# A change to a kernel

A Trainium2 kernel in Tile. Each change is traced through the code before it is run; then its result is given, and at the end why.

## The inputs

From the reference program:

~~~python
D_MODEL = 1024
BATCH = 1
SEQ = 512
DEPTH = 2
GRID_W = 64
CTX_LEN = 256
N_MOD = 9
D_FF = 2816
DEEPNORM_ALPHA = (2.0 * DEPTH) ** 0.25
DEEPNORM_BETA = (8.0 * DEPTH) ** -0.25
LN_EPS = 1e-6
GLA_HEADS = 4
GLA_DK = 32
GLA_DV = 64
GLA_GATE_RANK = 16
GLA_GATE_TAU = 16.0
GLA_CHUNK = 64
GLA_W = GLA_HEADS * GLA_DV
SWA_Q_HEADS = 8
SWA_KV_HEADS = 2
SWA_HEAD_DIM = 64
SWA_WINDOW = 128
SWA_BLOCK = 128
SWA_W = SWA_Q_HEADS * SWA_HEAD_DIM
ROPE_BASE = 10000.0
RWKV_HEADS = 4
RWKV_N = 64
RWKV_DECAY_RANK = 64
RWKV_A_RANK = 64
RWKV_GATE_RANK = 128
RWKV_GN_EPS = 64e-5
RWKV_W = RWKV_HEADS * RWKV_N
RWKV_SIZES = (RWKV_W, RWKV_W, RWKV_W, RWKV_DECAY_RANK, RWKV_DECAY_RANK,
              RWKV_A_RANK, RWKV_A_RANK, RWKV_GATE_RANK)
RWKV_IN = 3 * RWKV_W + 2 * RWKV_DECAY_RANK + 2 * RWKV_A_RANK + RWKV_GATE_RANK
D_IN = (2 * GLA_HEADS * GLA_DK + 2 * GLA_W + 2 * GLA_GATE_RANK
        + SWA_W + 2 * SWA_KV_HEADS * SWA_HEAD_DIM + RWKV_IN)
~~~

The reference program's inputs, by name, type and shape:

~~~text
x: float32 [1, 512, 1024]
c: float32 [1, 1024]
ctx: float32 [1, 256, 1024]
c_ctx: float32 [1024]
w_ada: float32 [2, 1024, 9216]
b_ada: float32 [2, 9216]
ffn1_wg: float32 [2, 1024, 2816]
ffn1_wu: float32 [2, 1024, 2816]
ffn1_wd: float32 [2, 2816, 1024]
ffn2_wg: float32 [2, 1024, 2816]
ffn2_wu: float32 [2, 1024, 2816]
ffn2_wd: float32 [2, 2816, 1024]
ln_g: float32 [2, 3, 1024]
ln_b: float32 [2, 3, 1024]
w_in: float32 [2, 1024, 2720]
w_out: float32 [2, 1024, 1024]
gla_gate_up: float32 [2, 2, 16, 128]
gla_gate_bias: float32 [2, 2, 128]
gla_norm_g: float32 [2, 256]
swa_sink: float32 [2, 8]
rwkv_mu: float32 [2, 1152]
rwkv_w0: float32 [2, 2, 256]
rwkv_w_up: float32 [2, 2, 64, 256]
rwkv_a0: float32 [2, 2, 256]
rwkv_a_up: float32 [2, 2, 64, 256]
rwkv_g_up: float32 [2, 128, 256]
rwkv_k_k: float32 [2, 256]
rwkv_k_a: float32 [2, 256]
rwkv_r_k: float32 [2, 4, 64]
rwkv_gn_g: float32 [2, 256]
rwkv_gn_b: float32 [2, 256]
~~~

## The kernel

This version passes the check below. Parts that the changes do not touch are left out, as marked.

~~~python
import math
from contextlib import ExitStack
import numpy as np
import concourse.bass as bass
import concourse.tile as tile
from concourse import mybir
F32 = mybir.dt.float32
F32R = mybir.dt.float32r
U32 = mybir.dt.uint32
AF = mybir.ActivationFunctionType
ALU = mybir.AluOpType
PSUM = bass.MemoryType.PSUM
DRAM = bass.MemoryType.DRAM
P = 128
D = 1024
KT = D // P
NX = 512
NC = 256
NT = NX + NC
DEPTH = 2
DFF = 2816
FT = DFF // P
GROUPS = (0, 4, 8, 12, 16, 19, 22)
GMAX = 5
NMOD = 9
ALPHA = (2.0 * DEPTH) ** 0.25
LN_EPS = 1e-6
GN_EPS = 64e-5
C0 = math.exp(-0.5)
TAU = 16.0
NEG = -1.0e30
V_BADA = 0
V_LNG = 72
V_LNB = 96
V_GB = 120
V_NG = 122
V_MU = 124
V_W0 = 133
V_A0 = 137
V_KK = 141
V_KA = 143
V_RK = 145
V_GG = 147
V_GNB = 149
V_SINK = 151
NV = 159
T_RW = 0
T_GQ = 9
T_GK = 10
T_GV = 11
T_GG = 13
T_GZ = 15
T_SQ = 16
T_SK = 20
T_SV = 21
NIN = 22
class Stream:
    def __init__(self, name, idx, n, side):
        self.name, self.idx, self.n, self.side = name, idx, n, side
        self.nb, self.nch, self.nseg = n // P, n // 32, n // 256
X = Stream("x", 0, NX, "left")
C = Stream("c", 1, NC, "right")
def _consts():
# ... lines 64 to 100 left out
    c["i16"] = np.tile(np.eye(16, dtype=f)[None], (P, 1, 1))
# ... lines 102 to 105 left out
    for lv in range(5):
# ... lines 107 to 137 left out
CONSTS = _consts()
class K:
    def __init__(self, ctx, tc, ins, out):
        self.ctx, self.tc, self.nc, self.ins, self.out = ctx, tc, tc.nc, ins, out
    def pool(self, es, name, side=None, bufs=1):
        return es.enter_context(self.tc.tile_pool(name=name, bufs=bufs, side=side))
    def setup(self):
# ... lines 145 to 147 left out
        self.stp = self.pool(ctx, "stp")
        self.open_psum(1, 2, 1)
        self.dp = ctx.enter_context(tc.tile_pool(name="dp", bufs=1, space=DRAM))
        X.up = self.pool(ctx, "upx")
        self.ces = ExitStack()
        C.up = self.pool(self.ces, "upc", "right")
        cc = self.cp.tile([P, KT, 2], F32, name="cc")
        nc.scalar.dma_start(cc, self.ins["cc"])
        self.sc = self.cp.tile([P, KT, 32], F32, name="sc")
# ... lines 157 to 161 left out
        for l in range(DEPTH):
            v = self.cp.tile([P, NV], F32, name=f"vec{l}")
            nc.scalar.dma_start(v, self.ins["vec"][l])
            self.vec.append(v)
            self.ms.append([self.cp.tile([P, KT, 2], F32, name=f"ms{l}_{i}") for i in range(NMOD)])
            d = self.cp.tile([P, 22], F32, name=f"dv{l}")
# ... lines 168 to 173 left out
        self.eps = self.cp.tile([P, 2], F32, name="eps")
# ... lines 175 to 178 left out
        self.im1 = {s.name: [self.dp.tile([16, 4160], F32, name=f"im1{s.name}{i}") for i in range(2)] for s in (X, C)}
        self.im2 = {s.name: [self.dp.tile([16, 4160], F32, name=f"im2{s.name}{i}") for i in range(2)] for s in (X, C)}
        self.nbatch = 0
        self.spill = {(s.name, l): self.dp.tile([P, KT, s.n], F32, name=f"spill{s.name}{l}")
                      for s in (X, C) for l in range(DEPTH)}
    def load_consts(self, pool, names):
        for n in names:
            t = pool.tile(list(CONSTS[n].shape), F32, name=f"c_{n}")
            self.nc.scalar.dma_start(t, self.ins[f"c_{n}"])
            self.c[n] = t
    def open_psum(self, ln, mm, mi):
        self.pes = ExitStack()
        self.nbank = {"ln": ln, "mm": mm, "mi": mi}
        self.pm = self.psum_pool(self.pes, f"pm{mm}")
    def psum_pool(self, es, name):
        return es.enter_context(self.tc.tile_pool(name=name, bufs=1, space=PSUM))
    def pln(self, name):
        return self.pm.tile([P, 512], F32, name=name, tag="ln", bufs=self.nbank["ln"])
    def pmm(self, name):
        return self.pm.tile([P, 512], F32, name=name, tag="mm", bufs=self.nbank["mm"])
    def weights(self, es, s, raw, n):
        self.wpool["f"] = (self.pool(es, f"wf{s.name}{len(self.wnames)}", s.side), raw, n)
        self.wnames.append(0)
    def dump(self, name, t, n):
        pass
    def mark(self, name):
        pass
    def ada_chunk(self, l, ch):
        nc = self.nc
        ps = self.pln(f"ada{l}_{ch}")
        for qt in range(4):
            w = self.wpool["f"][0].tile([P, 2, 256], F32, name=f"wa{l}_{ch}_{qt}", tag="wada", bufs=3)
# ... lines 211 to 216 left out
        r = self.wpool["f"][0].tile([P, 256], F32, name=f"adr{l}_{ch}", tag="adr", bufs=1)
# ... lines 218 to 226 left out
    def ada_some(self, n):
        self.credit += n
        while self.credit >= 1 and self.pending:
            self.credit -= 1
            self.ada_chunk(*self.pending.pop(0))
    def ada_need(self, l, i):
        while any(x[0] < l or (x[0] == l and x[1] // 4 <= i) for x in self.pending):
            self.ada_chunk(*self.pending.pop(0))
    def load_split(self, ap, k0, n, name, lane):
        nc = self.nc
        wp, nr, nw = self.wpool[lane]
        raw = wp.tile([P, 4, P], F32, name=f"r_{name}", tag="raw", bufs=nr)
        nc.sync.dma_start(raw[:, :n], ap[:, k0:k0 + n])
        hi = wp.tile([P, 4, P], F32R, name=f"h_{name}", tag="whi", bufs=nw)
        lo = wp.tile([P, 4, P], F32R, name=f"l_{name}", tag="wlo", bufs=nw)
        nc.scalar.activation(hi[:, :n], raw[:, :n], AF.Copy)
        self.nsplit += 1
        e = nc.vector if self.nsplit % 2 else nc.gpsimd
        e.tensor_tensor(lo[:, :n], raw[:, :n], hi[:, :n].bitcast(F32), ALU.subtract)
        return hi, lo
    def product(self, ps, ap, mh, ml, n, N, name, lane="f"):
        nc = self.nc
        step = 4 if n % 4 == 0 or n > 6 else (n + 1) // 2 if n > 4 else n
        for k0 in range(0, n, step):
            w = min(step, n - k0)
            hi, lo = self.load_split(ap, k0, w, f"{name}_{k0}", lane)
            for k in range(w):
                for a, (wt, mv) in enumerate(((hi, mh), (hi, ml), (lo, mh))):
                    kk = k0 + k
                    nc.tensor.matmul(ps[:, :N], wt[:, k, :], mv[kk][:, :N],
                                     start=kk == 0 and a == 0, stop=kk == n - 1 and a == 2)
    def split(self, hi, lo, src):
        self.nc.scalar.activation(hi, src, AF.Copy)
        self.nc.gpsimd.tensor_tensor(lo, src, hi.bitcast(F32), ALU.subtract)
    def new_u(self, s, nm):
        s.uh = [s.up.tile([P, s.n], F32R, name=f"uh{s.name}{k}_{nm}", tag=f"uh{k}") for k in range(KT)]
        s.ul = [s.up.tile([P, s.n], F32R, name=f"ul{s.name}{k}_{nm}", tag=f"ul{k}") for k in range(KT)]
    def mod_vectors(self, s, l, i, ln):
        nc = self.nc
        nm = f"{s.name}{l}_{i}"
        sh, sc = self.ms[l][3 * i][:, :, s.idx], self.ms[l][3 * i + 1][:, :, s.idx]
        A = self.cp.tile([P, KT], F32, name=f"A{nm}", tag="mvA", bufs=3)
        B = self.cp.tile([P, KT], F32, name=f"B{nm}", tag="mvB", bufs=3)
# ... lines 270 to 280 left out
    def gate_vector(self, s, l, i):
        g = self.cp.tile([P, KT], F32, name=f"gt{s.name}{l}_{i}", tag="gt", bufs=3)
        self.nc.vector.tensor_scalar(g, self.ms[l][3 * i + 2][:, :, s.idx], 1.0 if i == 1 else 0.5, None, ALU.mult)
        return g
    def modulate(self, s, j, t, A, B, pool):
        nc = self.nc
        uf = pool.tile([P, s.n], F32, name="uf", tag="uf", bufs=2)
        nc.vector.tensor_scalar(uf, t, A[:, j:j + 1], B[:, j:j + 1], ALU.mult, ALU.add)
        self.split(s.uh[j], s.ul[j], uf)
    def ffn(self, s, l, f, pool, r, between=0, pmm=None):
# ... lines 291 to 296 left out
        H = {}
        def hidden(m):
# ... lines 299 to 303 left out
            sg = pool.tile([P, n], F32, name="sg" + nm, tag="sg", bufs=2)
            nc.scalar.activation(sg, pg[:, :n], AF.Silu)
            nc.vector.tensor_tensor(sg, sg, pu[:, :n], ALU.mult)
            h = pool.tile([P, n], F32R, name="hh" + nm, tag="hh", bufs=GMAX)
            hlo = pool.tile([P, n], F32R, name="hl" + nm, tag="hl", bufs=GMAX)
# ... lines 309 to 325 left out
    def ln_stat(self, s, j, r, pool):
        nc = self.nc
        n = s.n
        if j == 0:
            s.acc1 = pool.tile([P, n], F32, name="acc1", tag="sg", bufs=2)
            s.acc2 = pool.tile([P, n], F32, name="acc2", tag="sg", bufs=2)
            s.shift = pool.tile([P, n], F32, name="shift", tag="shift")
# ... lines 333 to 339 left out
        else:
            sq = pool.tile([P, n], F32, name="sq", tag="uf", bufs=2)
# ... lines 342 to 344 left out
    def ln_apply(self, s, r, pool, emit):
# ... lines 346 to 355 left out
        ms = pool.tile([P, 4, q], F32, name="lnms", tag="uf", bufs=2)
# ... lines 357 to 370 left out
    def ln_next(self, s, l, i, ln, r, pool, rdst=None):
        nc = self.nc
        self.ada_need(l, 3 * i + 1)
        A, B = self.mod_vectors(s, l, i, ln)
        ll, li = ln
        ag = self.cp.tile([P, 2, KT], F32, name=f"ag{s.name}{l}_{i}", tag="ag", bufs=3)
# ... lines 377 to 379 left out
        def emit(j, t):
            self.modulate(s, j, t, A, B, pool)
            nc.scalar.activation(t, t, AF.Identity, scale=ag[:, 0, j:j + 1], bias=ag[:, 1, j:j + 1])
            if rdst is not None:
                nc.sync.dma_start(rdst[:, j, :], t)
        self.ln_apply(s, r, pool, emit)
    def ln_out(self, s, r, pool):
        nc = self.nc
        v = self.vec[DEPTH - 1]
        def emit(j, t):
            nc.scalar.activation(t, t, AF.Identity, scale=v[:, V_LNG + 16 + j:V_LNG + 17 + j],
                                 bias=v[:, V_LNB + 16 + j:V_LNB + 17 + j])
            nc.sync.dma_start(self.out[j * P:(j + 1) * P, :], t)
        self.ln_apply(s, r, pool, emit)
    def pmi(self, name):
        return self.pm.tile([P, 512], F32, name=name, tag="mi", bufs=self.nbank["mi"])
    def inproj(self, s, l, m, bank=None):
        ps = (bank or self.pmi)(f"pi{s.name}{l}_{m}")
        self.product(ps, self.ins["win"][l, m], s.uh, s.ul, KT, s.n, f"i{s.name}{l}_{m}", "m")
        return ps
    def rw_feature(self, s, l, m, pool, dst, bank):
# ... lines 401 to 403 left out
        F = pool.tile([P, n + 2], F32, name=f"rwF{l}_{m}", tag="rwF")
        S = pool.tile([P, n], F32, name=f"rwS{l}_{m}", tag="rwS")
# ... lines 406 to 412 left out
    def rwkv(self, s, l, wy, y, state, psm=None, psi=None):
# ... lines 414 to 416 left out
        nm = f"{s.name}{l}"
        self.mark("rwkv" + nm)
        alone = psm is not None
        with ExitStack() as es:
            fp = self.pool(es, f"rwf{nm}", s.side)
            sp = self.pool(es, f"rws{nm}", s.side)
            if psm is None:
                pp = self.psum_pool(es, f"rwp{nm}")
                psm = lambda name: pp.tile([P, 512], F32, name=name, tag="l", bufs=4)
            self.load_consts(fp, ("rwm", "lvm", "rst64", "i16"))
            wup = fp.tile([P, 256], F32, name="wup")
            aup = fp.tile([P, 256], F32, name="aup")
            gup = fp.tile([P, 256], F32, name="gup")
# ... lines 430 to 432 left out
            T = [{}, {}]
            if l == 0:
                z = sp.tile([P, 520], F32, name="zero", tag="GM")
# ... lines 436 to 438 left out
            def feature(name, m, p=None):
                t = fp.tile([P, n], F32, name=f"{name}_{m}", tag=name, bufs=1 if p is None else 2)
                self.rw_feature(s, l, m, sp, t, psi)
                for q in ((0, 1) if p is None else (p,)):
                    T[q][name] = t
                return t
            class Lane:
                pass
            def lane(p):
                ln = Lane()
                ln.p, ln.T, ln.y, ln.psm = p, T[p], y[p], psm
                ln.w = (wup, aup, gup)
                ln.sp, ln.wy, ln.VU, ln.vts, ln.seen, ln.seenp, ln.state = sp, wy, None, set(), set(), set(), state
                return ln
            def project(p):
                kx = feature("kx", 2 + p, p)
                k = fp.tile([P, n], F32, name=f"kk{p}", tag="kk", bufs=2)
                sq = sp.tile([P, n], F32, name=f"ksq{p}", tag="rwS")
# ... lines 457 to 472 left out
            def others():
                project(1)
                if wy:
                    feature("zg", 8)
                    nc.scalar.activation(T[0]["zg"], T[0]["zg"], AF.Sigmoid)
# ... lines 478 to 480 left out
            for p in range(2):
                ln = lane(p)
                if wy:
                    T[p]["pr"] = fp.tile([P, n], F32, name=f"pr{p}", tag="pr")
# ... lines 485 to 490 left out
                if wy:
                    self.rw_out(s, l, ln)
                    self.dump(f"{s.name}mix{6 + p}_{l}", ln.y, n)
    def rw_values(self, ln, nm, seg, dst):
        nc = self.nc
        pv = ln.psm("tv" + nm)
        for a in range(2):
            t0 = seg * 256 + a * P
            nc.tensor.transpose(pv[:, a * P:(a + 1) * P], ln.T["vv"][:, t0:t0 + P], self.c["ident"])
        for d in dst:
            for c2 in range(2):
                hs = slice(64 * c2, 64 * c2 + 64)
                nc.scalar.activation(ln.VU[hs, d, c2::2].rearrange("p a h t -> p a (h t)"),
                                     pv[hs, :256].rearrange("p (a t) -> p a t", a=2), AF.Copy)
    def rw_inverse16(self, s, ln, GM, Xt, new):
# ... lines 506 to 512 left out
        B = GM[:, :, :, :, 1, :].rearrange("p d h a t -> p (d h a) t")
# ... lines 514 to 516 left out
        N, M = sq16(new("sg", [272], 2)), new("sg", [272], 2)
# ... lines 518 to 521 left out
        Y = new("TY", [512])
        T = Y[:, 272:336]
# ... lines 524 to 526 left out
        AX = mybir.AxisListType.X
# ... lines 528 to 546 left out
        O = sq16(new("sg", [272], 2))
# ... lines 548 to 553 left out
    def rw_batch(self, s, l, ln, segs, end):
        nc, c = self.nc, self.c
        vec, dv = self.vec[l], self.dv[l]
        p, T, sp, wy, y = ln.p, ln.T, ln.sp, ln.wy, ln.y
        wup, aup, _ = ln.w
        nm = f"{s.name}{l}{p}{segs[0]}"
        self.mark("  batch" + nm)
        W = 256
        sl = [slice(g * W, g * W + W) for g in segs]
        pc = slice(p * P, (p + 1) * P)
        H = [slice(0, 64), slice(64, 128)]
        def new(tag, shape, bufs=1):
            return sp.tile([P] + shape, F32, name=f"{tag}{nm}", tag=tag, bufs=bufs)
# ... lines 567 to 575 left out
        VU = [ln.VU[:, i] for i in vi]
        KB = new("KB", [2, 2, 4, 64])
        kt, bt = KB[:, :, :, 0::3, :], KB[:, :, :, 1:3, :]
        KR = new("KR", [2, 12, 64])
        L = new("L", [2, W])
        er = new("er", [2, 4, 65])
        HB = new("HB", [2, 2, 4, 64])
        rst = c["rst64"].rearrange("p c t -> p (c t)")
# ... lines 584 to 595 left out
        DC = []
# ... lines 597 to 601 left out
        nc.scalar.activation(L, L, AF.Exp, scale=C0)
# ... lines 603 to 628 left out
        GM = new("GM", [2, 2, 2, 6, 64])
# ... lines 630 to 655 left out
        R = new("KB", [2, 2, 2, 2, 64])
        pt = ln.psm("kap" + nm)
# ... lines 658 to 668 left out
                nc.tensor.transpose(pt[:, :, ch, :], HB[:, d, ch // 2, i:i + 2].rearrange("p s t -> p (s t)"), c["ident"])
            nc.scalar.activation(GM[:, d, :, :, 4:6, :].rearrange("p h a c t -> p (h a) (c t)"),
                                 pt.rearrange("p h (a c) t -> p (h a) (c t)", c=2), AF.Copy)
        pa = ln.psm("av" + nm).rearrange("p (d a h t) -> p d a h t", d=2, a=2, h=2)
# ... lines 673 to 680 left out
        for lv in range(2):
            ML = new("ML", [512]).rearrange("p (i t) -> p i t", t=64)
            nc.gpsimd.tensor_tensor(ML, GM[:, :, :, :, 1, :].rearrange("p d h a t -> p (d h a) t"),
                                    c["lvm"][:, lv].unsqueeze(1).to_broadcast([P, 8, 64]), ALU.mult)
            TT = new("TY", [512]).rearrange("p (i t) -> p i t", t=64)
# ... lines 686 to 690 left out
            Y = new("TY", [512]).rearrange("p (i t) -> p i t", t=64)
# ... lines 692 to 708 left out
        RP = new("HB", [2, 2, 4, 64])
        PSI = new("L", [2, 4, 64])
# ... lines 711 to 747 left out
        py = None
# ... lines 749 to 752 left out
        for n in range(4):
# ... lines 754 to 767 left out
            if not fin:
                if s is C and end and n == 3:
                    zn = self.stp.tile([P, 2, 64], F32, name=f"Z{nm}{n}", tag=f"Zst{p}")
                else:
                    zn = sp.tile([P, 2, 64], F32, name=f"Z{nm}{n}", tag="Z", bufs=2)
                nc.vector.tensor_tensor(zn, pz[:, n], PSI[:, :, n, :], ALU.add)
                z = zn
        ln.state[p] = z
# ... lines 776 to 780 left out
    def rw_out(self, s, l, ln):
        nc, c = self.nc, self.c
        vec = self.vec[l]
        n, p, T, y, sp = s.n, ln.p, ln.T, ln.y, ln.sp
        sq = sp.tile([P, n], F32, name=f"rosq{l}{p}", tag="rwS")
# ... lines 786 to 801 left out
        pg = ln.psm("rog")
        nc.tensor.matmul(pg[:, :n], ln.w[2][:, p * P:(p + 1) * P], T["zg"], start=True, stop=True)
        nc.vector.tensor_tensor(y, y, pg[:, :n], ALU.mult)
    def gla(self, s, l, wy, o, state, es, psm, side, psi=None):
        nc, c = self.nc, self.c
        vec, dv = self.vec[l], self.dv[l]
        n, nb, nch = s.n, s.nb, s.nch
        nm = f"{s.name}{l}"
        self.mark("gla" + nm)
        if True:
            fp = self.pool(es, f"glf{nm}", side)
            sp = self.pool(es, f"gls{nm}", side)
            full = lambda t, b=1, pool=sp: pool.tile([P, n], F32, name=f"{t}{nm}", tag=t, bufs=b)
            self.load_consts(fp, ("glm", "rst32"))
            rst = c["rst32"].rearrange("p c t -> p (c t)")[:, :n]
            gu = fp.tile([48, 256], F32, name="ggu")
            nc.sync.dma_start(gu, self.ins["ggu"][l])
            ps = self.inproj(s, l, T_GZ, psi)
            z = fp.tile([48, n], F32, name="glz", tag="glz")
# ... lines 821 to 828 left out
            vtok = fp.tile([P, nb, 256], F32, name="glvt")
            for m in range(2):
                ps = self.inproj(s, l, T_GV + m, psi)
                v = full("glQS", 2)
                nc.vector.tensor_copy(v, ps[:, :n])
                pt = psm("glvt").rearrange("p (a t) -> p a t", t=P)
                for tb in range(nb):
                    nc.tensor.transpose(pt[:, tb, :], v[:, tb * P:(tb + 1) * P], c["ident"])
                nc.scalar.activation(vtok[:, :, m * P:(m + 1) * P], pt[:, :nb, :], AF.Copy)
            gate = []
            if wy:
                for m in range(2):
                    ps = self.inproj(s, l, T_GG + m, psi)
                    g = full(f"glg{m}", 1, fp)
                    nc.scalar.activation(g, ps[:, :n], AF.Silu)
                    gate.append(g)
            yield
            lg, cum = [], []
            for d in range(2):
                a, e = full("gla_a"), full("gla_e")
                x = fp.tile([P, n], F32, name=f"glx{d}")
                pg = psm("glz")
                nc.tensor.matmul(pg[:, :n], gu[:, d * P:(d + 1) * P], z, start=True, stop=True)
                nc.scalar.activation(a, pg[:, :n], AF.Abs, bias=vec[:, V_GB + d:V_GB + d + 1])
                nc.scalar.activation(x, pg[:, :n], AF.Relu, scale=-1.0, bias=dv[:, 20 + d:21 + d])
                nc.scalar.activation(a, a, AF.Exp, scale=-1.0)
                nc.scalar.activation(e, a, AF.Ln, bias=1.0)
                nc.vector.tensor_tensor(x, x, e, ALU.add)
                cm = fp.tile([P, n], F32, name=f"glc{d}")
                if d == 0:
                    nc.vector.tensor_tensor_scan(cm, rst, x, 0.0, ALU.mult, ALU.add)
                else:
                    nc.vector.tensor_tensor_scan(cm[:, ::-1], rst, x[:, ::-1], 0.0, ALU.mult, ALU.add)
                lg.append(x)
                cum.append(cm)
            cv = lambda a: a.rearrange("p (c t) -> p c t", t=32)
            qd, Sall = [], []
            for d in range(2):
                cm = cum[d]
                ed = full("gla_e")
                nc.scalar.activation(ed, cm, AF.Exp, scale=-1.0 / TAU)
                if wy:
                    Q = fp.tile([P, n], F32, name=f"glqd{d}")
                    nc.gpsimd.tensor_tensor(Q, q, ed, ALU.mult)
                    qd.append(Q)
                end = 31 if d == 0 else 0
                Dc = sp.tile([P, nch], F32, name=f"glD{d}", tag="glD", bufs=2)
                nc.vector.tensor_copy(Dc, cv(ed)[:, :, end])
                kh = full("gla_a")
                nc.vector.tensor_tensor(cv(kh), cv(cm)[:, :, end:end + 1].to_broadcast([P, nch, 32]), cv(cm), ALU.subtract)
                nc.scalar.activation(kh, kh, AF.Exp, scale=-1.0 / TAU)
                nc.vector.tensor_tensor(kh, kh, k, ALU.mult)
                kt = sp.tile([P, nb, P], F32, name=f"glkt{d}", tag="glkt")
                pt = psm("glkt").rearrange("p (a t) -> p a t", t=P)
                for tb in range(nb):
                    nc.tensor.transpose(pt[:, tb, :], kh[:, tb * P:(tb + 1) * P], c["ident"])
                nc.scalar.activation(kt, pt[:, :nb, :], AF.Copy)
                U = sp.tile([P, nb, 4, 64], F32, name=f"glU{d}", tag="glU")
                for c4 in range(4):
                    pu = psm("glU").rearrange("p (a t) -> p a t", t=64)
                    rs = slice(32 * c4, 32 * c4 + 32)
                    for tb in range(nb):
                        for h in range(4):
                            nc.tensor.matmul(pu[32 * h:32 * h + 32, tb, :], kt[rs, tb, 32 * h:32 * h + 32],
                                             vtok[rs, tb, 64 * h:64 * h + 64], start=True, stop=True)
                    nc.scalar.activation(U[:, :, c4, :], pu[:, 0:nb, :], AF.Copy)
                U = U.rearrange("p a b c -> p (a b) c")
                S = fp.tile([P, nch, 64], F32, name=f"glS{d}")
                order = list(range(nch)) if d == 0 else list(range(nch - 1, -1, -1))
                if s is C:
                    nc.gpsimd.memset(S[:, order[0], :], 0.0)
                else:
                    nc.gpsimd.tensor_copy(S[:, order[0], :], state["S", d])
                for a, b in zip(order, order[1:] + [None]):
                    if b is None:
                        if s is X:
                            break
                        dst = self.stp.tile([P, 64], F32, name=f"glSe{d}_{l}", tag=f"glSe{d}")
                        state["S", d] = dst
                    else:
                        dst = S[:, b, :]
                    nc.vector.scalar_tensor_tensor(dst, S[:, a, :], Dc[:, a:a + 1], U[:, a, :], ALU.mult, ALU.add)
                Sall.append(S)
            if not wy:
                return
            Acc = fp.tile([P, 4, nb, 32], F32, name="glA", tag="glz")
            cf, cb = cum
            def level(K_, Q_, lv):
                for h in range(4):
                    pa = psm("glA")[:, 0:32 * nb].rearrange("p (a t) -> p a t", t=32)
                    hs = slice(32 * h, 32 * h + 32)
                    for tb in range(nb):
                        for c4 in range(4):
                            ts = slice(tb * P + c4 * 32, tb * P + c4 * 32 + 32)
                            nc.tensor.matmul(pa[32 * c4:32 * c4 + 32, tb, :], K_[hs, ts], Q_[hs, ts], start=True, stop=True)
                    m = c["glm"][:, lv].unsqueeze(1).to_broadcast([P, nb, 32])
                    if lv == 0:
                        nc.vector.tensor_tensor(Acc[:, h], pa, m, ALU.mult)
                    else:
                        nc.vector.copy_predicated(Acc[:, h], m.bitcast(U32), pa)
            Q2 = full("glQS", 2)
            nc.gpsimd.tensor_scalar(Q2, q, 2.0, None, ALU.mult)
            level(k, Q2, 0)
            for lv in range(5):
                hb = 1 << lv
                v4 = lambda a: a.rearrange("p (m s t) -> p m s t", s=2, t=hb)
                QS = full("glQS", 2)
                sh = [P, n // (2 * hb), hb]
                if lv == 0:
                    nc.gpsimd.tensor_copy(v4(QS)[:, :, 0, :], v4(lg[1])[:, :, 0, :])
                    nc.gpsimd.tensor_copy(v4(QS)[:, :, 1, :], v4(lg[0])[:, :, 1, :])
                    KS = k
                else:
                    KS = full("glKS", 2)
# ... lines 943 to 949 left out
                    nc.vector.tensor_tensor(KS, KS, k, ALU.mult)
                nc.scalar.activation(QS, QS, AF.Exp, scale=-1.0 / TAU)
                nc.gpsimd.tensor_tensor(QS, QS, q, ALU.mult)
                level(KS, QS, lv + 1)
            for c4 in range(4):
                rs = slice(32 * c4, 32 * c4 + 32)
                po = psm("glPV")[:, 0:64 * nb].rearrange("p (b a t) -> p b a t", b=2, a=nb)
                for p in range(2):
                    for tb in range(nb):
                        for h2 in range(2):
                            h = 2 * p + h2
                            nc.tensor.matmul(po[64 * h2:64 * h2 + 64, p, tb, :], vtok[rs, tb, 64 * h:64 * h + 64],
                                             Acc[rs, h, tb, :], start=True, stop=True)
                for p in range(2):
                    ov = o[p].rearrange("p (a c t) -> p a c t", c=4, t=32)[:, :, c4, :]
                    nc.scalar.activation(ov, po[:, p], AF.Copy)
            for p in range(2):
                po = psm("glSQ").rearrange("p (c t) -> p c t", t=32)
                for ch in range(nch):
                    for d in range(2):
                        for h2 in range(2):
                            hs = slice(32 * (2 * p + h2), 32 * (2 * p + h2) + 32)
                            ts = slice(ch * 32, ch * 32 + 32)
                            nc.tensor.matmul(po[64 * h2:64 * h2 + 64, ch, :], Sall[d][hs, ch, :], qd[d][hs, ts],
                                             start=d == 0, stop=d == 1)
                nc.vector.tensor_tensor(o[p], o[p], po[:, :nch].rearrange("p c t -> p (c t)"), ALU.add)
                sq = full("gla_e")
                nc.scalar.activation(sq, o[p], AF.Square)
                pr = psm("glrms")
# ... lines 979 to 984 left out
    def swa(self, s, l, wy, o, state, es, psm, pss, side, psi=None):
# ... lines 986 to 988 left out
        n, nb = s.n, s.nb
        nm = f"{s.name}{l}"
        self.mark("swa" + nm)
        if True:
# ... lines 993 to 996 left out
            def rope(a):
                ps = psm("rope")
                nc.tensor.matmul(ps, c["prm"], a, start=True, stop=True)
                t = sp.tile([P, NX], F32, name="ropet", tag="ropet", bufs=1)
                nc.vector.tensor_tensor(t, ps, c["sin"], ALU.mult)
                nc.gpsimd.tensor_tensor(a, a, c["cos"], ALU.mult)
                nc.vector.tensor_tensor(a, a, t, ALU.add)
            def stacked(a, m, name):
                t = fp.tile([P, 2, 2, m], F32R, name=name + nm)
                for g in range(2):
                    src = a[64 * g:64 * g + 64, :m]
                    own, other = slice(64 * g, 64 * g + 64), slice(64 - 64 * g, 128 - 64 * g)
                    for hs in (own, other):
                        nc.scalar.activation(t[hs, g, 0], src, AF.Copy)
                    nc.vector.tensor_tensor(t[own, g, 1], src, t[own, g, 0].bitcast(F32), ALU.subtract)
                    nc.gpsimd.tensor_tensor(t[other, g, 1], src, t[own, g, 0].bitcast(F32), ALU.subtract)
                return t
            kv = self.stp if s is C else fp
            ps = self.inproj(s, l, T_SK, psi)
            k = kv.tile([P, n], F32, name=f"swk{nm}", tag="swk" + s.name)
# ... lines 1017 to 1020 left out
            v = sp.tile([P, n], F32, name="swv", tag="swv", bufs=1)
            nc.scalar.activation(v, ps[:, :n], AF.Copy)
            vtok = kv.tile([P, nb, P], F32, name=f"swvt{nm}", tag="swvt" + s.name)
            pt = psm("swvt").rearrange("p (a t) -> p a t", t=P)
            for tb in range(nb):
                nc.tensor.transpose(pt[:, tb, :], v[:, tb * P:(tb + 1) * P], c["ident"])
# ... lines 1027 to 1032 left out
            KC = stacked(state["k"], NC, "swKC")
            KX = stacked(k, n, "swKX") if s is X else None
            sink8 = fp.tile([P, 8], F32, name="swsk" + nm)
            nc.vector.tensor_scalar(sink8, vec[:, V_SINK:V_SINK + 8], 1.0 / sc, None, ALU.mult)
            def queries(j):
                ps = self.inproj(s, l, T_SQ + j, psi)
                q = sp.tile([P, n], F32, name=f"swq{j}", tag="swq", bufs=1)
# ... lines 1040 to 1042 left out
                QS = sp.tile([P, 2, n], F32R, name=f"swQS{j}", tag="swQS", bufs=2)
# ... lines 1044 to 1050 left out
            for j in range(4):
                QS, nxt = nxt, queries(j + 1) if j < 3 else None
                for qb in range(nb):
# ... lines 1054 to 1057 left out
                    PT = sp.tile([P, 2, 5, P], F32, name="swPT", tag="swPT")
                    for g in range(2):
                        h = j + 4 * g
                        qs = QS[:, g, qb * P:(qb + 1) * P]
                        st = sp.tile([P, 4], F32, name="swst", tag="swst", bufs=4)
                        e = sp.tile([P, 642], F32, name="swSs", tag="swSs")
                        S = pss("swS")
# ... lines 1065 to 1088 left out
                                nc.tensor.transpose(pt[:, i, :], e[:, (b0 + i) * P:(b0 + i + 1) * P], c["ident"])
# ... lines 1090 to 1099 left out
    def mix(self, s, l, alone, state):
        wy = s is X or l < DEPTH - 1
        nm = f"{s.name}{l}"
        with ExitStack() as es:
            mo = [None] * KT
            def outs(name, js):
                if not wy:
                    return
                mp = self.pool(es, f"{name}{nm}", s.side)
                for j in js:
                    mo[j] = mp.tile([P, s.n], F32, name=f"mo{j}_{nm}")
            def bank(pool, tag, bufs, w=512):
                return lambda name: pool.tile([P, w], F32, name=name, tag=tag, bufs=bufs)
            if alone:
                outs("mo", range(KT))
                pp = self.psum_pool(es, "xp" + nm)
                pr, pt = bank(pp, "l", 2), bank(pp, "t", 2)
                side = "right" if s.side == "left" else "left"
                rw = self.rwkv(s, l, wy, mo[6:8], state, pr, pt)
                next(rw)
                with ExitStack() as e2:
                    pg = bank(self.psum_pool(e2, "xg" + nm), "g", 4)
                    gl = self.gla(s, l, wy, mo[0:2], state, e2, pg, side, pt)
                    next(rw)
                    next(gl)
# ... lines 1125 to 1133 left out
            else:
# ... lines 1135 to 1139 left out
                with ExitStack() as e2:
                    pp = self.psum_pool(e2, "glp" + nm)
                    for _ in self.gla(s, l, wy, mo[0:2], state, e2, bank(pp, "g", 4), s.side):
                        pass
                with ExitStack() as e2:
                    pp = self.psum_pool(e2, "swp" + nm)
                    self.swa(s, l, wy, mo[2:6], state, e2, bank(pp, "t", 2), bank(pp, "s", 1, 1024), s.side)
            self.mark("mixs" + nm)
            if wy:
# ... lines 1149 to 1165 left out
    def first(self, s, between):
        nc = self.nc
        with ExitStack() as es:
            rp = self.pool(es, f"r{s.name}0", s.side)
            pool = self.pool(es, f"f{s.name}0", s.side)
            r = [rp.tile([P, s.n], F32, name=f"r{s.name}0_{j}") for j in range(KT)]
            self.weights(es, s, 8 if s is C else 4, 3 if s is C else 2)
            self.ada_need(0, 1)
            A, B = self.mod_vectors(s, 0, 0, None)
# ... lines 1175 to 1179 left out
            with ExitStack() as e2:
                pmm = None
                if s is C:
                    pp = self.psum_pool(e2, "mmc")
                    pmm = lambda name: pp.tile([P, 512], F32, name=name, tag="mmc", bufs=2)
                self.ffn(s, 0, 0, pool, r, between, pmm)
            self.ln_next(s, 0, 1, (0, 0), r, pool, self.spill[s.name, 0])
    def rest(self, s, l, between):
        with ExitStack() as es:
            rp = self.pool(es, f"r{s.name}{l + 1}", s.side)
            pool = self.pool(es, f"f{s.name}{l + 1}", s.side)
            r = [rp.tile([P, s.n], F32, name=f"r{s.name}{l + 1}_{j}") for j in range(KT)]
# ... lines 1192 to 1205 left out
        state = [{} for _ in range(DEPTH)]
# ... lines 1207 to 1227 left out
    def cols(w):
        L, kk, mm = w.shape
        return w.reshape(L, kk // P, P, mm // P, P).transpose(0, 3, 2, 1, 4)
# ... lines 1231 to 1260 left out
    def put(c0, x):
        n = x.shape[1] // P
        v[:, :, c0:c0 + n] = x.reshape(DEPTH, n, P).transpose(0, 2, 1)
# ... lines 1264 to 1281 left out
def build(tc, ins, out):
    with ExitStack() as ctx:
        K(ctx, tc, ins, out).run()
def kernel(**inputs):
# ... lines 1286 to 1289 left out
    for name, a in layout(inputs).items():
        arrays[f"in_{name}"] = a
        ins[name] = nc.dram_tensor(f"in_{name}", a.shape, mybir.dt.from_np(a.dtype), kind="ExternalInput").ap()
    out = nc.dram_tensor("out_0", (D, NX), F32, kind="ExternalOutput").ap()
# ... lines 1294 to 1298 left out
~~~

## The check

Each version is built for the chip and then run in the instruction-level simulator with its race detector on. The run must end, and the outputs must be finite and agree with the reference within bounds. A version can fail by a data race, a semaphore race, a deadlock, NaN or inf, wrong values, a read of memory that it has not written, or a refusal by the build. The simulator fills memory that was never written with NaN and refuses most reads of bytes that still belong to an earlier tile. Tile gives a tile its slot at its first write; tiles of one tag take their slots in the order in which the code first writes them, while other ready work may be reordered; a deadlock over slots is found when the kernel is built. The race detector takes semaphore waits and drains, with what follows from them, as order. Queue order serves between TensorE's matmuls and transposes, except in the row-tile case below; on another engine it does not order a compute instruction's write after an earlier compute instruction's read, whatever the distance. It also counts as data races, when nothing orders them, two engines on one PSUM bank and 32-partition quadrant, reads included; two matmuls from different row tiles of one tiling mode into one bank and quadrant; and two Pool instructions in which different Q7 cores both read or both write the same 16 partitions, the cores being counted from each operand's start partition. A wait on an engine's compute instruction covers its earlier compute instructions. Most reads of SBUF or PSUM bytes last written under another tensor's name are refused, padding included.

## Change 1, to the kernel above

~~~diff
--- before.py
+++ after.py
@@ -813,7 +813,6 @@
             sp = self.pool(es, f"gls{nm}", side)
             full = lambda t, b=1, pool=sp: pool.tile([P, n], F32, name=f"{t}{nm}", tag=t, bufs=b)
             self.load_consts(fp, ("glm", "rst32"))
-            rst = c["rst32"].rearrange("p c t -> p (c t)")[:, :n]
             gu = fp.tile([48, 256], F32, name="ggu")
             nc.sync.dma_start(gu, self.ins["ggu"][l])
             ps = self.inproj(s, l, T_GZ, psi)
@@ -831,7 +830,7 @@
                 ps = self.inproj(s, l, T_GV + m, psi)
                 v = full("glQS", 2)
                 nc.vector.tensor_copy(v, ps[:, :n])
-                pt = psm("glvt").rearrange("p (a t) -> p a t", t=P)
+                pt = psm("glvt")[:, 0:512].rearrange("p (a t) -> p a t", t=P)
                 for tb in range(nb):
                     nc.tensor.transpose(pt[:, tb, :], v[:, tb * P:(tb + 1) * P], c["ident"])
                 nc.scalar.activation(vtok[:, :, m * P:(m + 1) * P], pt[:, :nb, :], AF.Copy)
@@ -843,9 +842,10 @@
                     nc.scalar.activation(g, ps[:, :n], AF.Silu)
                     gate.append(g)
             yield
+            cv = lambda a: a.rearrange("p (c t) -> p c t", t=32)
             lg, cum = [], []
             for d in range(2):
-                a, e = full("gla_a"), full("gla_e")
+                a, e = full("glKS", 2), full("gla_e")
                 x = fp.tile([P, n], F32, name=f"glx{d}")
                 pg = psm("glz")
                 nc.tensor.matmul(pg[:, :n], gu[:, d * P:(d + 1) * P], z, start=True, stop=True)
@@ -855,14 +855,14 @@
                 nc.scalar.activation(e, a, AF.Ln, bias=1.0)
                 nc.vector.tensor_tensor(x, x, e, ALU.add)
                 cm = fp.tile([P, n], F32, name=f"glc{d}")
+                rst = c["rst32"].rearrange("p c t -> p (c t)")[:, :n]
                 if d == 0:
                     nc.vector.tensor_tensor_scan(cm, rst, x, 0.0, ALU.mult, ALU.add)
                 else:
                     nc.vector.tensor_tensor_scan(cm[:, ::-1], rst, x[:, ::-1], 0.0, ALU.mult, ALU.add)
                 lg.append(x)
                 cum.append(cm)
-            cv = lambda a: a.rearrange("p (c t) -> p c t", t=32)
-            qd, Sall = [], []
+            kh, qd, D = [], [], []
             for d in range(2):
                 cm = cum[d]
                 ed = full("gla_e")
@@ -872,60 +872,79 @@
                     nc.gpsimd.tensor_tensor(Q, q, ed, ALU.mult)
                     qd.append(Q)
                 end = 31 if d == 0 else 0
-                Dc = sp.tile([P, nch], F32, name=f"glD{d}", tag="glD", bufs=2)
+                Dc = sp.tile([P, nch], F32, name=f"glD{d}")
                 nc.vector.tensor_copy(Dc, cv(ed)[:, :, end])
-                kh = full("gla_a")
-                nc.vector.tensor_tensor(cv(kh), cv(cm)[:, :, end:end + 1].to_broadcast([P, nch, 32]), cv(cm), ALU.subtract)
-                nc.scalar.activation(kh, kh, AF.Exp, scale=-1.0 / TAU)
-                nc.vector.tensor_tensor(kh, kh, k, ALU.mult)
-                kt = sp.tile([P, nb, P], F32, name=f"glkt{d}", tag="glkt")
-                pt = psm("glkt").rearrange("p (a t) -> p a t", t=P)
-                for tb in range(nb):
-                    nc.tensor.transpose(pt[:, tb, :], kh[:, tb * P:(tb + 1) * P], c["ident"])
-                nc.scalar.activation(kt, pt[:, :nb, :], AF.Copy)
-                U = sp.tile([P, nb, 4, 64], F32, name=f"glU{d}", tag="glU")
-                for c4 in range(4):
-                    pu = psm("glU").rearrange("p (a t) -> p a t", t=64)
-                    rs = slice(32 * c4, 32 * c4 + 32)
+                D.append(Dc)
+                h = fp.tile([P, n], F32, name=f"glkh{d}")
+                nc.vector.tensor_tensor(cv(h), cv(cm)[:, :, end:end + 1].to_broadcast([P, nch, 32]), cv(cm), ALU.subtract)
+                nc.scalar.activation(h, h, AF.Exp, scale=-1.0 / TAU)
+                nc.vector.tensor_tensor(h, h, k, ALU.mult)
+                kh.append(h)
+            def double(w):
+                for d in range(2):
+                    Dv = D[d].rearrange("p (m s) -> p m s", s=2)
+                    kv = kh[d].rearrange("p (m s t) -> p m s t", s=2, t=w)
+                    bc = [P, n // (2 * w), w]
+                    nc.vector.tensor_tensor(kv[:, :, d], kv[:, :, d], Dv[:, :, 1 - d:2 - d].to_broadcast(bc), ALU.mult)
+                    if wy:
+                        qv = qd[d].rearrange("p (m s t) -> p m s t", s=2, t=w)
+                        nc.gpsimd.tensor_tensor(qv[:, :, 1 - d], qv[:, :, 1 - d], Dv[:, :, d:d + 1].to_broadcast(bc), ALU.mult)
+                    D2 = sp.tile([P, n // (2 * w)], F32, name=f"glD{d}_{w}")
+                    nc.vector.tensor_tensor(D2, Dv[:, :, 0], Dv[:, :, 1], ALU.mult)
+                    D[d] = D2
+            def states():
+                Sall = []
+                for d in range(2):
+                    kt = sp.tile([P, nb, P], F32, name=f"glkt{d}", tag="glkt")
+                    pt = psm("glkt")[:, 0:512].rearrange("p (a t) -> p a t", t=P)
+                    for tb in range(nb):
+                        nc.tensor.transpose(pt[:, tb, :], kh[d][:, tb * P:(tb + 1) * P], c["ident"])
+                    nc.scalar.activation(kt, pt[:, :nb, :], AF.Copy)
+                    U = psm("glU")[:, 0:512].rearrange("p (a t) -> p a t", t=64)
                     for tb in range(nb):
                         for h in range(4):
-                            nc.tensor.matmul(pu[32 * h:32 * h + 32, tb, :], kt[rs, tb, 32 * h:32 * h + 32],
-                                             vtok[rs, tb, 64 * h:64 * h + 64], start=True, stop=True)
-                    nc.scalar.activation(U[:, :, c4, :], pu[:, 0:nb, :], AF.Copy)
-                U = U.rearrange("p a b c -> p (a b) c")
-                S = fp.tile([P, nch, 64], F32, name=f"glS{d}")
-                order = list(range(nch)) if d == 0 else list(range(nch - 1, -1, -1))
-                if s is C:
-                    nc.gpsimd.memset(S[:, order[0], :], 0.0)
-                else:
-                    nc.gpsimd.tensor_copy(S[:, order[0], :], state["S", d])
-                for a, b in zip(order, order[1:] + [None]):
-                    if b is None:
-                        if s is X:
-                            break
-                        dst = self.stp.tile([P, 64], F32, name=f"glSe{d}_{l}", tag=f"glSe{d}")
-                        state["S", d] = dst
+                            nc.tensor.matmul(U[32 * h:32 * h + 32, tb, :], kt[:, tb, 32 * h:32 * h + 32],
+                                             vtok[:, tb, 64 * h:64 * h + 64], start=True, stop=True)
+                    S = fp.tile([P, nb, 64], F32, name=f"glS{d}")
+                    order = list(range(nb)) if d == 0 else list(range(nb - 1, -1, -1))
+                    if s is C:
+                        nc.gpsimd.memset(S[:, order[0], :], 0.0)
                     else:
-                        dst = S[:, b, :]
-                    nc.vector.scalar_tensor_tensor(dst, S[:, a, :], Dc[:, a:a + 1], U[:, a, :], ALU.mult, ALU.add)
-                Sall.append(S)
+                        nc.gpsimd.tensor_copy(S[:, order[0], :], state["S", d])
+                    for a, b in zip(order, order[1:] + [None]):
+                        if b is None:
+                            if s is X:
+                                break
+                            dst = self.stp.tile([P, 64], F32, name=f"glSe{d}_{l}", tag=f"glSe{d}")
+                            state["S", d] = dst
+                        else:
+                            dst = S[:, b, :]
+                        nc.vector.scalar_tensor_tensor(dst, S[:, a, :], D[d][:, a:a + 1], U[:, a, :], ALU.mult, ALU.add)
+                    Sall.append(S)
+                return Sall
             if not wy:
+                double(32)
+                double(64)
+                states()
                 return
             Acc = fp.tile([P, 4, nb, 32], F32, name="glA", tag="glz")
+            A = fp.tile([P, 4, nb, P], F32, name="glB")
             cf, cb = cum
             def level(K_, Q_, lv):
-                for h in range(4):
-                    pa = psm("glA")[:, 0:32 * nb].rearrange("p (a t) -> p a t", t=32)
-                    hs = slice(32 * h, 32 * h + 32)
-                    for tb in range(nb):
-                        for c4 in range(4):
-                            ts = slice(tb * P + c4 * 32, tb * P + c4 * 32 + 32)
-                            nc.tensor.matmul(pa[32 * c4:32 * c4 + 32, tb, :], K_[hs, ts], Q_[hs, ts], start=True, stop=True)
-                    m = c["glm"][:, lv].unsqueeze(1).to_broadcast([P, nb, 32])
+                m = c["glm"][:, lv].unsqueeze(1).unsqueeze(1).to_broadcast([P, 2, nb, 32])
+                for p in range(2):
+                    pa = psm("glA").rearrange("p (h a t) -> p h a t", h=2, t=32)[:, :, 0:nb]
+                    for h2 in range(2):
+                        hs = slice(64 * p + 32 * h2, 64 * p + 32 * h2 + 32)
+                        for tb in range(nb):
+                            for c4 in range(4):
+                                ts = slice(tb * P + c4 * 32, tb * P + c4 * 32 + 32)
+                                nc.tensor.matmul(pa[32 * c4:32 * c4 + 32, h2, tb, :], K_[hs, ts], Q_[hs, ts],
+                                                 start=True, stop=True)
                     if lv == 0:
-                        nc.vector.tensor_tensor(Acc[:, h], pa, m, ALU.mult)
+                        nc.vector.tensor_tensor(Acc[:, 2 * p:2 * p + 2], pa, m, ALU.mult)
                     else:
-                        nc.vector.copy_predicated(Acc[:, h], m.bitcast(U32), pa)
+                        nc.vector.copy_predicated(Acc[:, 2 * p:2 * p + 2], m.bitcast(U32), pa)
             Q2 = full("glQS", 2)
             nc.gpsimd.tensor_scalar(Q2, q, 2.0, None, ALU.mult)
             level(k, Q2, 0)
@@ -953,26 +972,54 @@
                 level(KS, QS, lv + 1)
             for c4 in range(4):
                 rs = slice(32 * c4, 32 * c4 + 32)
-                po = psm("glPV")[:, 0:64 * nb].rearrange("p (b a t) -> p b a t", b=2, a=nb)
-                for p in range(2):
+                nc.vector.tensor_copy(A[rs, :, :, rs], Acc[rs])
+            for p in range(2):
+                pa = psm("glA").rearrange("p (h a t) -> p h a t", h=2, t=32)[:, :, 0:nb]
+                for h2 in range(2):
+                    hs = slice(64 * p + 32 * h2, 64 * p + 32 * h2 + 32)
                     for tb in range(nb):
-                        for h2 in range(2):
-                            h = 2 * p + h2
-                            nc.tensor.matmul(po[64 * h2:64 * h2 + 64, p, tb, :], vtok[rs, tb, 64 * h:64 * h + 64],
-                                             Acc[rs, h, tb, :], start=True, stop=True)
-                for p in range(2):
-                    ov = o[p].rearrange("p (a c t) -> p a c t", c=4, t=32)[:, :, c4, :]
-                    nc.scalar.activation(ov, po[:, p], AF.Copy)
+                        for c4 in range(4):
+                            t0, t1 = tb * P + 32 * c4, tb * P + 32 * (c4 ^ 1)
+                            nc.tensor.matmul(pa[32 * c4:32 * c4 + 32, h2, tb, :], kh[c4 % 2][hs, t0:t0 + 32],
+                                             qd[c4 % 2][hs, t1:t1 + 32], start=True, stop=True)
+                for c4 in range(4):
+                    rs = slice(32 * c4, 32 * c4 + 32)
+                    nc.scalar.activation(A[rs, 2 * p:2 * p + 2, :, 32 * (c4 ^ 1):32 * (c4 ^ 1) + 32], pa[rs], AF.Copy)
+            double(32)
             for p in range(2):
-                po = psm("glSQ").rearrange("p (c t) -> p c t", t=32)
-                for ch in range(nch):
+                pa = psm("glA").rearrange("p (h a t) -> p h a t", h=2, t=64)[:, :, 0:nb]
+                for h2 in range(2):
+                    hs = slice(64 * p + 32 * h2, 64 * p + 32 * h2 + 32)
+                    for tb in range(nb):
+                        for d in range(2):
+                            t0, t1 = tb * P + 64 * d, tb * P + 64 - 64 * d
+                            nc.tensor.matmul(pa[64 * d:64 * d + 64, h2, tb, :], kh[d][hs, t0:t0 + 64],
+                                             qd[d][hs, t1:t1 + 64], start=True, stop=True)
+                for d in range(2):
+                    rs = slice(64 * d, 64 * d + 64)
+                    dst = A[rs, 2 * p:2 * p + 2, :, 64 - 64 * d:128 - 64 * d]
+                    if d:
+                        nc.vector.tensor_copy(dst, pa[rs])
+                    else:
+                        nc.scalar.activation(dst, pa[rs], AF.Copy)
+            double(64)
+            Sall = states()
+            for p in range(2):
+                po = psm("glPV")
+                for tb in range(nb):
+                    for h2 in range(2):
+                        h = 2 * p + h2
+                        nc.tensor.matmul(po[64 * h2:64 * h2 + 64, tb * P:(tb + 1) * P], vtok[:, tb, 64 * h:64 * h + 64],
+                                         A[:, h, tb, :], start=True, stop=True)
+                nc.scalar.activation(o[p], po[:, :n], AF.Copy)
+                po = psm("glSQ")
+                for tb in range(nb):
                     for d in range(2):
                         for h2 in range(2):
                             hs = slice(32 * (2 * p + h2), 32 * (2 * p + h2) + 32)
-                            ts = slice(ch * 32, ch * 32 + 32)
-                            nc.tensor.matmul(po[64 * h2:64 * h2 + 64, ch, :], Sall[d][hs, ch, :], qd[d][hs, ts],
-                                             start=d == 0, stop=d == 1)
-                nc.vector.tensor_tensor(o[p], o[p], po[:, :nch].rearrange("p c t -> p (c t)"), ALU.add)
+                            nc.tensor.matmul(po[64 * h2:64 * h2 + 64, tb * P:(tb + 1) * P], Sall[d][hs, tb, :],
+                                             qd[d][hs, tb * P:(tb + 1) * P], start=d == 0, stop=d == 1)
+                nc.vector.tensor_tensor(o[p], o[p], po[:, :n], ALU.add)
                 sq = full("gla_e")
                 nc.scalar.activation(sq, o[p], AF.Square)
                 pr = psm("glrms")
@@ -1118,7 +1165,7 @@
                 rw = self.rwkv(s, l, wy, mo[6:8], state, pr, pt)
                 next(rw)
                 with ExitStack() as e2:
-                    pg = bank(self.psum_pool(e2, "xg" + nm), "g", 4)
+                    pg = bank(self.psum_pool(e2, "xg" + nm), "g", 2, 1024)
                     gl = self.gla(s, l, wy, mo[0:2], state, e2, pg, side, pt)
                     next(rw)
                     next(gl)
@@ -1139,7 +1186,7 @@
                 outs("mos", (2, 3, 4, 5))
                 with ExitStack() as e2:
                     pp = self.psum_pool(e2, "glp" + nm)
-                    for _ in self.gla(s, l, wy, mo[0:2], state, e2, bank(pp, "g", 4), s.side):
+                    for _ in self.gla(s, l, wy, mo[0:2], state, e2, bank(pp, "g", 2, 1024), s.side):
                         pass
                 with ExitStack() as e2:
                     pp = self.psum_pool(e2, "swp" + nm)
~~~

### Trace

1. The diff, hunk by hunk.
- Hunk 1 removes `rst` from the head of `gla`; hunk 3 rebuilds it inside the `d` loop.
- Hunk 2 slices `psm("glvt")[:, 0:512]`.
- Hunk 3 moves `cv` up and moves `a` from tag `gla_a` to `glKS` with 2 bufs.
- Hunk 4 drops the `glD` tag and keeps `glkh{d}` in `fp`. It adds `double(w)` and `states()`, where `U` stays in PSUM and `S` is `[P, nb, 64]`. It adds `A` (`glB`, `[P, 4, nb, P]`), and `level` puts two heads into one PSUM tile.
- Hunk 5 fills `A` by blocks of 32 and 64, then runs `glPV` and `glSQ` per 128-token block.
- Hunks 6 and 7 change tag `g` from 4 slots of 512 columns to 2 slots of 1024.

2. PSUM space. Four slots of 2 KiB become two of 4 KiB per partition, 4 banks either way. Each `psm` tile now spans two banks, columns 0 to 511 and 512 to 1023.

3. `rst` and `glKS`. `load_consts(fp, ("glm", "rst32"))` comes before the `yield`. Could another load rename `c["rst32"]` in between? The printed `rwkv` loads `rwm`, `lvm`, `rst64` and `i16`, so it does not. Each `a` is last read by `activation(e, a, AF.Ln, ...)`, well before the first `KS = full("glKS", 2)` at `lv` 1, so both slots are free.

4. `level`, run by hand. `psm("glA").rearrange("p (h a t) -> p h a t", h=2, t=32)` gives `a` = 1024 / 64 = 16, so `h2` steps 512 columns, one bank.
- For X (`nb` = 4), `h2` = 0 writes columns 0 to 127 of the first bank from rows `hs` = 0:32.
- `h2` = 1 writes columns 512 to 639 of the second bank from rows 32:64.
- At `p` = 1 the rows are 64:96 and 96:128, in a new tile.

Do two row tiles share a bank? Within a tile they do not, since `h2` picks row tile and bank together. A reused slot waits on the reader of the earlier tile, which waited on its matmuls. Each tile has one reader instruction with one PSUM input, and it reads only `[:, :, 0:nb]`, all written.

5. The off-diagonal blocks. The 32 level uses the layout of step 4, with ScalarE as sole reader. At the 64 level `a` = 1024 / 128 = 8, and `h2` again steps one bank. Output `pa[64*d:64*d+64, h2, tb, :]` covers 64 columns, at most column 255 within the bank. ScalarE reads partitions 0:64 and VectorE reads 64:128, which are different quadrants. Every matmul has `start=True, stop=True`, so no sum depends on bits left by another.

6. Coverage of `A`. Rows 0:32 get columns 0:32 from `Acc`, 32:64 from `c4 ^ 1` = 1, and 64:128 from `d` = 0. Rows 96:128 get 96:128, then 64:96, then 0:64 from `d` = 1. Rows 32:64 and 64:96 mirror these. All 128 columns are written for both `p` before `A[:, h, tb, :]` is read.

7. Decay arithmetic. For `d` = 0, `double` scales keys of the first half by `Dv[:, :, 1]`, the decay of the second half, and queries of the second half by `Dv[:, :, 0]`. For `d` = 1 the halves swap, which matches the reversed scan. With `n` = 512, `D` has 16, 8, then 4 = `nb` columns; with `n` = 256 it has 8, 4, then 2. At `c4` = 0 forward keys of chunk 0 meet queries of chunk 1, and at `c4` = 1 backward keys of chunk 1 meet queries of chunk 0. These reads precede `double(32)` in code, and Tile orders the in-place writes after them. The names `glD{d}` and `glD{d}_{w}` are distinct. The Pool multiply has all operands starting at partition 0, so each core stays on its own 16 partitions.

8. `states()`. `kt[:, tb, ...]` and `vtok[:, tb, ...]` now use all 128 rows, so there is one row tile and four column tiles in disjoint quadrants. `U[:, a, :]` for `a` up to 3 lies in columns 0 to 255 and is written on all partitions. `scalar_tensor_tensor` takes one PSUM tensor, `U`, with `S` and the scalar `D[d]` in SBUF at partition 0. Slots alternate `glkt`, `glU`, `glkt`, `glU`. The `d` = 0 chain that frees `glU` needs nothing from `d` = 1, so no cycle forms. The removed ScalarE copy of `pu` took its wait on the matmuls with it, and the VectorE read of `U` now carries that wait.

9. `glPV`. It uses full rows, and `h2` selects output partitions 0:64 or 64:128. Columns `tb * P` to `tb * P + 127` stay in the first bank, and `po[:, :n]` is fully written.

10. `glSQ`, run by hand for `p` = 0. The output is `po[64*h2:64*h2+64, tb*P:(tb+1)*P]` and the rows are `hs` = `32*h2`.
- `tb` 0, `d` 0, `h2` 0: rows 0:32, partitions 0:64, columns 0 to 127, start.
- `h2` 1: rows 32:64, partitions 64:128, start.
- `d` 1 repeats both and accumulates.
- `tb` 3: columns 384 to 511, still the first bank.

Two row tiles do write one bank here. The check counts this as a race only on the same bank and quadrant. Row tile 0 writes quadrants 0 and 1 only, and row tile 1 writes quadrants 2 and 3 only, so they never meet. The Trainium skill, PSUM — Partial Sum Buffer, states that a first matmul clears the written bits of the bank only on the quadrants it writes. So the `h2` = 1 start leaves the open `h2` = 0 group alone. The start at `tb` + 1 comes after both groups of `tb` have closed, and it clears bits, not data.

11. SBUF growth for X, per partition. Added: `A` 4·4·128·4 = 8192 B and two `glkh` 4096 B, together 12288 B. Removed: `gla_a` 2048 B, `glU` 4·4·64·4 = 4096 B, and `S` falling from 2·4096 to 2·1024, 6144 B, together 12288 B. Only the small `glD` tiles remain. For C with `wy` the sums are 6144 B added and 1024 + 2048 + 3072 = 6144 B removed. Without `wy`, two `glKS` slots and `glkh` add 4096 B against the same 6144 B removed.

12. Left-out lines. The uses of `psm("glrms")`, the middle of the `lv` loop, the `q` and `k` projections, and any use of `pg` later in `mix` are not printed. `psm("glrms")` now receives a 1024-column tile, and nothing is assumed about these lines. The printed `pg[:, :n]` for `glz` stays in the first bank.

13. Weighing. No printed line yields a fault: banks, slots, coverage of `A` and the decay factors all close. The riskiest new access is the pair of row tiles writing one `glA` tile, closed by `rearrange("p (h a t) -> p h a t", h=2, t=32)` on a 1024-column tile, which gives each `h2` its own bank. Next is the shared bank in `glSQ`, closed by `po[64 * h2:64 * h2 + 64, ...]`. The remaining risk lies in the unprinted users of the wider tiles and in a builder refusal of the five-term broadcast `m` across two banks; that term count is four dims, `[P, 2, nb, 32]`, the same rank as `pa`. The forecast is a pass.

Verdict before the run: it passes the check (chance of passing: 70 in 100).

### Result

The version passed the check.

## Why change 1 passed

A near version failed with a data race:

~~~text
PsumBankConflict: PSUM bank conflict (core 0): PE WRITE(glA_5173) and the earlier PE WRITE(glA_5173) both use PSUM bank 4, partitions 0-31, and nothing orders them: the earlier instruction is PE instruction #3156 and engine PE is only synchronized with PE instructions through #3125. PSUM collision: two Tensor Engine matmuls from different row tiles (stationary operands at SBUF partitions 0 and 32, tiling mode 32x32) write the same PSUM bank quadrant (partitions 0-31 and 0-31) without ordering. The PE array runs different row tiles of one tiling mode concurrently; on trn2 this is NRT error 1004 (PSUM_COLLISION) at 4 or more fp32 columns per matmul and silently wrong sums at 1-2 columns.
[cut]
~~~

From that version to this one (the hunks that bear on the fault; 3 others are left out):

~~~diff
--- before.py
+++ after.py
@@ -928,22 +928,22 @@
                 states()
                 return
-            G = 4 * nb
-            Acc = fp.tile([P, G, 32], F32, name="glA", tag="glz")
-            A = fp.tile([P, G, P], F32, name="glB")
+            Acc = fp.tile([P, 4, nb, 32], F32, name="glA", tag="glz")
+            A = fp.tile([P, 4, nb, P], F32, name="glB")
             cf, cb = cum
             def level(K_, Q_, lv):
-                pa = psm("glA")[:, 0:32 * G].rearrange("p (a t) -> p a t", t=32)
-                for h in range(4):
-                    hs = slice(32 * h, 32 * h + 32)
-                    for tb in range(nb):
-                        for c4 in range(4):
-                            ts = slice(tb * P + c4 * 32, tb * P + c4 * 32 + 32)
-                            nc.tensor.matmul(pa[32 * c4:32 * c4 + 32, h * nb + tb, :], K_[hs, ts], Q_[hs, ts],
-                                             start=True, stop=True)
-                m = c["glm"][:, lv].unsqueeze(1).to_broadcast([P, G, 32])
-                if lv == 0:
-                    nc.vector.tensor_tensor(Acc, pa, m, ALU.mult)
-                else:
-                    nc.vector.copy_predicated(Acc, m.bitcast(U32), pa)
+                m = c["glm"][:, lv].unsqueeze(1).unsqueeze(1).to_broadcast([P, 2, nb, 32])
+                for p in range(2):
+                    pa = psm("glA").rearrange("p (h a t) -> p h a t", h=2, t=32)[:, :, 0:nb]
+                    for h2 in range(2):
+                        hs = slice(64 * p + 32 * h2, 64 * p + 32 * h2 + 32)
+                        for tb in range(nb):
+                            for c4 in range(4):
+                                ts = slice(tb * P + c4 * 32, tb * P + c4 * 32 + 32)
+                                nc.tensor.matmul(pa[32 * c4:32 * c4 + 32, h2, tb, :], K_[hs, ts], Q_[hs, ts],
+                                                 start=True, stop=True)
+                    if lv == 0:
+                        nc.vector.tensor_tensor(Acc[:, 2 * p:2 * p + 2], pa, m, ALU.mult)
+                    else:
+                        nc.vector.copy_predicated(Acc[:, 2 * p:2 * p + 2], m.bitcast(U32), pa)
             Q2 = full("glQS", 2)
             nc.gpsimd.tensor_scalar(Q2, q, 2.0, None, ALU.mult)
@@ -973,32 +973,31 @@
             for c4 in range(4):
                 rs = slice(32 * c4, 32 * c4 + 32)
-                nc.vector.tensor_copy(A[rs, :, rs], Acc[rs])
-            pa = psm("glA")[:, 0:32 * G].rearrange("p (a t) -> p a t", t=32)
-            for h in range(4):
-                hs = slice(32 * h, 32 * h + 32)
-                for tb in range(nb):
-                    for c4 in range(4):
-                        d, t0 = c4 % 2, tb * P
-                        t1 = t0 + 32 * (c4 ^ 1)
-                        nc.tensor.matmul(pa[32 * c4:32 * c4 + 32, h * nb + tb, :],
-                                         kh[d][hs, t0 + 32 * c4:t0 + 32 * c4 + 32], qd[d][hs, t1:t1 + 32],
-                                         start=True, stop=True)
-            for c4 in range(4):
-                rs = slice(32 * c4, 32 * c4 + 32)
-                nc.scalar.activation(A[rs, :, 32 * (c4 ^ 1):32 * (c4 ^ 1) + 32], pa[rs], AF.Copy)
+                nc.vector.tensor_copy(A[rs, :, :, rs], Acc[rs])
+            for p in range(2):
+                pa = psm("glA").rearrange("p (h a t) -> p h a t", h=2, t=32)[:, :, 0:nb]
+                for h2 in range(2):
+                    hs = slice(64 * p + 32 * h2, 64 * p + 32 * h2 + 32)
+                    for tb in range(nb):
+                        for c4 in range(4):
+                            t0, t1 = tb * P + 32 * c4, tb * P + 32 * (c4 ^ 1)
+                            nc.tensor.matmul(pa[32 * c4:32 * c4 + 32, h2, tb, :], kh[c4 % 2][hs, t0:t0 + 32],
+                                             qd[c4 % 2][hs, t1:t1 + 32], start=True, stop=True)
+                for c4 in range(4):
+                    rs = slice(32 * c4, 32 * c4 + 32)
+                    nc.scalar.activation(A[rs, 2 * p:2 * p + 2, :, 32 * (c4 ^ 1):32 * (c4 ^ 1) + 32], pa[rs], AF.Copy)
             double(32)
             for p in range(2):
-                pa = psm("glA")[:, 0:128 * nb].rearrange("p (a t) -> p a t", t=64)
-                for h in (2 * p, 2 * p + 1):
-                    hs = slice(32 * h, 32 * h + 32)
+                pa = psm("glA").rearrange("p (h a t) -> p h a t", h=2, t=64)[:, :, 0:nb]
+                for h2 in range(2):
+                    hs = slice(64 * p + 32 * h2, 64 * p + 32 * h2 + 32)
                     for tb in range(nb):
                         for d in range(2):
                             t0, t1 = tb * P + 64 * d, tb * P + 64 - 64 * d
-                            nc.tensor.matmul(pa[64 * d:64 * d + 64, (h - 2 * p) * nb + tb, :],
-                                             kh[d][hs, t0:t0 + 64], qd[d][hs, t1:t1 + 64], start=True, stop=True)
+                            nc.tensor.matmul(pa[64 * d:64 * d + 64, h2, tb, :], kh[d][hs, t0:t0 + 64],
+                                             qd[d][hs, t1:t1 + 64], start=True, stop=True)
                 for d in range(2):
                     rs = slice(64 * d, 64 * d + 64)
-                    dst = A[rs, 2 * p * nb:2 * (p + 1) * nb, 64 - 64 * d:128 - 64 * d]
-                    if p:
+                    dst = A[rs, 2 * p:2 * p + 2, :, 64 - 64 * d:128 - 64 * d]
+                    if d:
                         nc.vector.tensor_copy(dst, pa[rs])
                     else:
@@ -1167,5 +1166,5 @@
                 next(rw)
                 with ExitStack() as e2:
-                    pg = bank(self.psum_pool(e2, "xg" + nm), "g", 4)
+                    pg = bank(self.psum_pool(e2, "xg" + nm), "g", 2, 1024)
                     gl = self.gla(s, l, wy, mo[0:2], state, e2, pg, side, pt)
                     next(rw)
@@ -1188,5 +1187,5 @@
                 with ExitStack() as e2:
                     pp = self.psum_pool(e2, "glp" + nm)
-                    for _ in self.gla(s, l, wy, mo[0:2], state, e2, bank(pp, "g", 4), s.side):
+                    for _ in self.gla(s, l, wy, mo[0:2], state, e2, bank(pp, "g", 2, 1024), s.side):
                         pass
                 with ExitStack() as e2:
~~~

The most fragile place is the packing of several heads into one `glA` tile. Each head takes its stationary operand from its own 32 rows, so each head is its own row tile. The check and the Trainium skill, PSUM — Partial Sum Buffer, agree: two row tiles of one tiling mode must not write one bank and quadrant without ordering.

The near version wrote all four heads into `psm("glA")[:, 0:32 * G]` with `G = 4 * nb`, at most 512 columns, one bank, at `pa[32 * c4:32 * c4 + 32, h * nb + tb, :]`. Heads 0 and 1, rows 0:32 and 32:64, both write partitions 0-31 at `c4` = 0. That fits the message: operands at partitions 0 and 32, mode 32x32, tile `glA_5173`. The pair is likely in `level`, the first such loop.

This version holds through `bank(pp, "g", 2, 1024)` and its twin for `pg`, with `rearrange("p (h a t) -> p h a t", h=2, t=32)`: `h2` steps 16·32 = 512 columns, one bank per row tile. With `t=64` it steps 8·64 = 512. The original kernel was protected by a fresh `psm("glA")` per `h`. `glSQ` shares a bank, but `po[64 * h2:64 * h2 + 64, ...]` separates the quadrants. A chip run: not run.

The trace in hindsight. Step 4 decided it: `h2` picks row tile and bank together, which is the pair the near version's message reports. Step 13 is false in "the five-term broadcast `m` across two banks": `m` is `[P, 2, nb, 32]`, four dims, an SBUF constant; `pa` is what spans two banks. Step 1 misnumbers the hunks: the diff has eight, `rst` is rebuilt in the fourth, not the third, and what the step calls hunks 4 to 7 are hunks 5 to 8. Step 11 holds in "two `glKS` slots and `glkh` add 4096 B": `a` moved from `gla_a` to `glKS`, and the recount is 2·1024 + 2·1024 = 4096 B, so that sum stands; the remaining SBUF sums also recount. Step 12 rested on left-out lines. The pass settles, for the simulator, the unprinted users of the wider tiles and the two-bank read of `pa`.

To carry over, when a change packs matmuls whose stationary operands start at different 32-row groups into one PSUM tile, compute bank and quadrant of each output and check that no two row tiles of one tiling mode share both without ordering; here, in `glA`, the head index steps a full 512 fp32 columns.
